# A change to a kernel

A Trainium2 kernel in raw Bass. Each change is traced through the code before it is run; then its result is given, and at the end why.

## The inputs

From the reference program:

~~~python
D_MODEL = 1024
BATCH = 1
SEQ = 1024
DEPTH = 2
DEC_BATCH = 8
DEC_SEQ = 1
PAST_LEN = 1024
PAGE_SIZE = 128
N_MIXERS = 2
N_ATTN_LAYERS = (DEPTH + N_MIXERS - 1) // N_MIXERS
N_RET_LAYERS = DEPTH // N_MIXERS
ATTN_HEAD_DIM = 64
ATTN_HEADS = D_MODEL // ATTN_HEAD_DIM
ATTN_KV_HEADS = 4
WINDOW = 128
ROPE_THETA = 10000.0
RET_KEY_DIM = 256
RET_HEADS = D_MODEL // RET_KEY_DIM
RET_VALUE_DIM = 2 * RET_KEY_DIM
RET_CHUNK = 128
D_FF = 256 * ((8 * D_MODEL // 3 + 255) // 256)
CONV_WIDTH = 3
LN_EPS = 1e-5
GN_EPS = 1e-5
DEEPNORM_ALPHA = (2.0 * DEPTH) ** 0.25
DEEPNORM_BETA = (8.0 * DEPTH) ** -0.25
kernel_name = 'swa_sink_retention_convffn_step'
_drawn_inputs = setup_inputs
def setup_inputs(seed: int = 0) -> dict:
    key = jax.random.key(seed)
    ks = jax.random.split(key, 20)
    def nrm(k, shape, scale):
        return jax.random.normal(k, shape, jnp.float32) * scale
    qkv_dim = (ATTN_HEADS + 2 * ATTN_KV_HEADS) * ATTN_HEAD_DIM
    ret_in_dim = 2 * RET_HEADS * RET_KEY_DIM + 2 * RET_HEADS * RET_VALUE_DIM
    return {
        'x_prompt': nrm(ks[0], (BATCH, SEQ, D_MODEL), 1.0),
        'x_sample': nrm(ks[1], (DEC_BATCH, DEC_SEQ, D_MODEL), 1.0),
        'cache_k_win': nrm(ks[2], (N_ATTN_LAYERS, DEC_BATCH, WINDOW, ATTN_KV_HEADS, ATTN_HEAD_DIM), 1.0),
        'cache_v_win': nrm(ks[3], (N_ATTN_LAYERS, DEC_BATCH, WINDOW, ATTN_KV_HEADS, ATTN_HEAD_DIM), 1.0),
        'state_ret': nrm(ks[4], (N_RET_LAYERS, DEC_BATCH, RET_HEADS, RET_KEY_DIM, RET_VALUE_DIM), 0.1),
        'state_conv': nrm(ks[5], (DEPTH, DEC_BATCH, CONV_WIDTH - 1, D_FF), 1.0),
        'attn_w_qkv': nrm(ks[6], (N_ATTN_LAYERS, D_MODEL, qkv_dim), D_MODEL ** -0.5),
        'attn_sinks': nrm(ks[7], (N_ATTN_LAYERS, ATTN_HEADS), 0.5),
        'attn_w_o': nrm(ks[8], (N_ATTN_LAYERS, ATTN_HEADS * ATTN_HEAD_DIM, D_MODEL), DEEPNORM_BETA * (ATTN_HEADS * ATTN_HEAD_DIM) ** -0.5),
        'ret_w_in': nrm(ks[9], (N_RET_LAYERS, D_MODEL, ret_in_dim), D_MODEL ** -0.5),
        'ret_w_o': nrm(ks[10], (N_RET_LAYERS, RET_HEADS * RET_VALUE_DIM, D_MODEL), DEEPNORM_BETA * (RET_HEADS * RET_VALUE_DIM) ** -0.5),
        'ffn_w_in': nrm(ks[11], (DEPTH, D_MODEL, 2 * D_FF), D_MODEL ** -0.5),
        'ffn_conv_w': nrm(ks[12], (DEPTH, CONV_WIDTH, D_FF), CONV_WIDTH ** -0.5),
        'ffn_conv_b': nrm(ks[13], (DEPTH, D_FF), 0.02),
        'ffn_w_out': nrm(ks[14], (DEPTH, D_FF, D_MODEL), DEEPNORM_BETA * D_FF ** -0.5),
        'ln_mix_g': 1.0 + nrm(ks[15], (DEPTH, D_MODEL), 0.02),
        'ln_mix_b': nrm(ks[16], (DEPTH, D_MODEL), 0.02),
        'ln_ffn_g': 1.0 + nrm(ks[17], (DEPTH, D_MODEL), 0.02),
        'ln_ffn_b': nrm(ks[18], (DEPTH, D_MODEL), 0.02),
    }
def setup_inputs(seed=0):
    import zlib
    import numpy as np
    out = dict(_drawn_inputs(seed))
    spreads = {}
    factors = {'attn_sinks': 46.471, 'ffn_conv_b': 8.0}
    for name, (base, spread) in spreads.items():
        noise = np.random.default_rng([zlib.crc32(name.encode()), seed]).standard_normal(out[name].shape)
        drawn = base * np.exp(spread * noise) if base else spread * noise
        out[name] = __import__('jax').numpy.asarray(drawn.astype(out[name].dtype))
    for name, factor in factors.items():
        out[name] = (out[name] * factor).astype(out[name].dtype)
    return out
~~~

## The kernel

This version passes the check below. Parts that the changes do not touch are left out, as marked.

~~~python
import math
import numpy as np
import concourse.bass as bass
from concourse import mybir
from contextlib import ExitStack
F32 = mybir.dt.float32
F32R = mybir.dt.float32r
ALU = mybir.AluOpType
ACT = mybir.ActivationFunctionType
AXX = mybir.AxisListType.X
P = 128
D = 1024
SEQ = 1024
NS = 8
TOK = SEQ + NS
KT = D // P
NCH = 3
CH = TOK // NCH
HD = 64
NG = 4
GH = 4
W = 128
NB = SEQ // W
# ... lines 24 to 34 left out
RAW = 3
# ... lines 36 to 38 left out
TOP = 229312
# ... lines 40 to 73 left out
def slab_table():
    slot, last = [], []
    for g in range(NG):
        for j in range(5):
            slot.append(j)
            last.append(J["qkv", g, NB] if j < 3 else J["ao", g, 23])
    def ffn(L, perm):
# ... lines 81 to 88 left out
        ends += [J["fin", L, 23]] * 4
        for e in ends:
            slot.append(perm[(len(slot) - n0) % 6])
            last.append(e)
# ... lines 93 to 95 left out
    for h in range(RH):
        for j in range(NT):
            slot.append((0, 1, 2, 5, 3, 4)[j % 6] if h == 0 else j % 4)
            last.append(max(J["p", h, j, ch] for ch in range(NCH)))
    o0 = len(slot)
    for h in range(RH):
        for j in range(4):
            slot.append(j)
            q = 2 * KT + 2 * j + 1
            last.append(J["o", h, q] if h < RH - 1 else J["o3", 0, q])
    f1 = len(slot)
    ffn(1, (4, 5, 0, 1, 2, 3))
    return slot, last, f0, r0, o0, f1
SLOT, LAST, S_F0, S_R, S_O, S_F1 = slab_table()
N_SLABS = len(SLOT)
def due_table():
    due, held = [], {}
    for s in range(N_SLABS):
        due.append(max(due[-1] if due else 0, held.get(SLOT[s], 0)))
        held[SLOT[s]] = LAST[s]
# ... lines 116 to 122 stand in the diff
        seen[p] += 1
        on_pool.append(p)
        nth.append(seen[p])
    return on_pool, nth
LO_POOL, LO_NTH = lo_table()
def f_slab(L, t, kind):
    base = S_F0 if L == 0 else S_F1
    n = t // 2
    return base + (2 * t + kind if t < 4 else 8 + 6 * (n - 2) + 2 + 2 * (t % 2) + kind)
def f_down(L, n):
    base = S_F0 if L == 0 else S_F1
    return base + (8 + 6 * n if n < NBLK - 2 else 62 + 2 * (n - NBLK + 2))
def up_index(L, t, ch):
    return L * FT * NCH + (ch * BATCH + t if t < BATCH else t * NCH + ch)
def evac_table():
    ev, adds, pairs, plain = {}, 0, 0, 0
    for key in JOBS:
        kind = key[0]
        if kind in ("ao", "dn", "fin", "o", "o3"):
            adds += 1
            ev[key] = ("yadd", adds)
        elif kind == "up":
            ev[key] = ("a_in" if key[3] == 0 else "gate", up_index(key[1], key[2], key[4]) + 1)
        elif kind == "p":
# ... lines 147 to 153 left out
EV = evac_table()
def last_square(K, ft):
    return K.ab[:, ft // 3, ft % 3 * CH:(ft % 3 + 1) * CH]
def att_bank(g, q):
    if q < 8:
# ... lines 159 to 170 stand in the diff
        elif kind == "up":
            _, L, t, which, ch = key
            b = 2 * t + which if t < BATCH else 3 * which + ch
        elif kind == "dn":
            b = (6, 7, 0, 1)[key[3] % 4]
        elif kind == "fin":
            b = key[2] % 6
        elif kind == "p":
            i = J[key] - J["p", key[1], *ret_jobs(key[1])[0]]
            b = i % 6 if key[1] == 0 and i < 12 else i % 3
        elif kind == "o":
# ... lines 182 to 184 left out
        bank[key] = b
        before[key] = held.get(b)
# ... lines 187 to 216 left out
SEMS = ("w_mean raw_in0 raw_in1 raw_in2 hi_done lo_pool lo_done jobs x_in0 x_in1 x_in2 x_in3 c_in e_in g_in x_hi x_lo yadd "
        "n_sum n_acc n_mean n_half n_cent n_sq n_sum2 n_var n_std n_inv n_scaled n_dx n_px n_x n_hi n_lo y_out "
        "f_in border a_in conv keep silu gate h_hi h_lo f_out "
        "p_in prod rot plain out_r0 out_r1 out_p0 out_p1").split()
ATT_SEMS = ("table_in turn_in cache_in rope_t v_in v_fp qk back t_hi t_lo score shifted small small2 expd "
            "inv probs pt pt_in heads heads_hi heads_lo kv_out win_out s_sc s_scc "
# ... lines 223 to 226 left out
            "s_out oin0 oin1 oin2 oin3 oin4 oin5").split()
def after(eng, sem, value):
# ... lines 229 to 237 stand in the diff
    return slice(2 * CH + part.start, 2 * CH + part.stop), part
def att_before(g, q):
    same = [r for r in range(q) if att_bank(g, r) == att_bank(g, q)]
    return same[-1] if same else None
# ... lines 242 to 247 left out
def build(nc, A):
    ctx = ExitStack()
    with ctx:
        K = Kit()
        K.A = A
        K.S = {n: ctx.enter_context(nc.semaphore(n)) for n in SEMS}
        K.T = {n: ctx.enter_context(nc.semaphore("a_" + n)) for n in ATT_SEMS}
        K.R = {n: ctx.enter_context(nc.semaphore("r_" + n)) for n in RET_SEMS}
        K.bank = [ctx.enter_context(nc.psum_tensor(f"bank{n}", [P, 512], F32)) for n in range(8)]
        def place(at):
            here = [at]
            def sb(name, shape, dt=F32):
                size = 4 * math.prod(shape[1:])
                t = nc.alloc_sbuf_tensor_at(name, shape, dt, offset=here[0], align_bytes=32)
                here[0] += (size + 31) // 32 * 32
# ... lines 263 to 268 stand in the diff
        K.wl = sb("wl", [P, 6, SLAB], F32R)
        K.xh = sb("xh", [P, KT, TOK], F32R)
        K.xl = sb("xl", [P, KT, TOK], F32R)
        K.y = sb("y", [P, KT, TOK])
        K.ident = sb("ident", [P, P])
        K.ones = sb("ones", [P, P])
        K.gbs = sb("gbs", [P, 4, 2, KT])
        K.eps = sb("eps", [P, 1])
        K.warm = sb("warm", [P, 1])
        K.taps = sb("taps", [P, FT * 4])
        K.past = sb("past", [P, FT, 2, NS])
        K.cout = sb("cout", [P, FT * 10])
        sb = place(REGION)
        K.ab = sb("f_ab", [P, 3, 2 + TOK])
        K.cv = sb("f_cv", [P, 3, CH])
        K.hh = sb("f_hh", [P, 2, 2, TOK], F32R)
# ... lines 285 to 291 stand in the diff
        K.a_vs = sb("a_vs", [NS, HD])
        K.a_qk = sb("a_qk", [P, 2, 384])
        K.a_prob = sb("a_prob", [P, 2, GH, 2 * W])
        K.a_st = sb("a_st", [P, 8, GH])
        K.a_pt = sb("a_pt", [P, 2, GH * W])
        K.a_oh = sb("a_oh", [P, 2, TOK], F32R)
        K.a_ol = sb("a_ol", [P, 2, TOK], F32R)
        K.a_sq = sb("a_sq", [HD, 5, NS])
        K.a_kc = sb("a_kc", [HD, NS, W])
        K.a_vc = sb("a_vc", [P, NS, HD])
        K.a_ss = sb("a_ss", [P, 32])
        K.a_new = sb("a_new", [32, NS + 1])
        K.a_of = sb("a_of", [P, 2, NS])
        K.a_sp = sb("a_sp", [32, W + 1])
        K.a_sst = sb("a_sst", [32, 8])
        K.a_spt = sb("a_spt", [P, 32])
        K.a_dg = sb("a_dg", [32, 32])
        K.a_pn = sb("a_pn", [NS, 32])
        K.mask = sb("mask", [P, 3 * W])
        K.sinkb = sb("sinkb", [P, NG * GH])
        K.sinkc = sb("sinkc", [32, NG])
        K.same = sb("same", [32, NS])
        K.a_t1 = sb("a_t1", [P, 2, 320])
        K.a_t2 = sb("a_t2", [P, 2, 320])
        sb("a_gap", [P, 1024])
        K.a_sm = sb("a_sm", [P, GH, 2 * W])
        K.a_qh = sb("a_qh", [P, 256], F32R)
        K.a_ql = sb("a_ql", [P, 256], F32R)
        K.a_kh = sb("a_kh", [P, KR * W], F32R)
        K.a_kl = sb("a_kl", [P, KR * W], F32R)
        K.cosT = sb("cosT", [P, NB + 1, 32])
        K.sinT = sb("sinT", [P, NB + 1, 32])
        sb = place(REGION)
        K.cosR = sb("cosR", [P, TOK])
        K.sinR = sb("sinR", [P, TOK])
        K.prod = sb("p_prod", [P, 4, CH])
        K.rot = sb("p_rot", [P, 2, 2, CH])
        K.plain = sb("p_plain", [P, 2, CH])
        K.obh = sb("r_obh", [P, 4, W], F32R)
        K.obl = sb("r_obl", [P, 4, W], F32R)
        K.ga = sb("r_ga", [P, RV])
        K.ob = K.ga[:, :].rearrange("p (a n) -> p a n", a=4)
        K.xv = sb("r_xv", [NS, RV])
        K.xu = sb("r_xu", [NS, RV])
        K.xo = sb("r_xo", [P, 4, NS])
        K.xoh = sb("r_xoh", [P, 4, NS], F32R)
        K.xol = sb("r_xol", [P, 4, NS], F32R)
        K.xs = sb("r_xs", [P, 2, NT, NS])
        K.st6 = sb("r_st6", [P, 6])
        K.st = sb("r_st", [P, 8])
        K.xst6 = sb("r_xst6", [NS, 6])
        K.xst = sb("r_xst", [NS, 8])
        K.dec = sb("r_dec", [P, 2, W + 5])
        K.state = sb("r_state", [P, 2, RV])
        K.s0 = sb("r_s0", [P, 2, 2, RV])
        K.vb = sb("r_vb", [P, RV])
        K.cxq = sb("r_cxq", [P, 2, 4, W])
        K.cxv = sb("r_cxv", [P, 4, W])
        K.cxg = sb("r_cxg", [P, 2, 4, W])
        K.kdh = sb("r_kdh", [P, RK], F32R)
        K.kdl = sb("r_kdl", [P, RK], F32R)
        K.inn = sb("r_inn", [P, W])
        K.ih = sb("r_ih", [P, W], F32R)
        K.il = sb("r_il", [P, W], F32R)
        K.qm = sb("r_qm", [P, 2, NS, NS])
        K.k16 = sb("r_k16", [P, 2, NS])
        K.m8 = sb("r_m8", [P, NS, NS])
        sb = place(BASE + 4 * SLAB * (RAW + 4))
        K.sh = sb("r_sh", [P, 2, RV], F32R)
        K.vh = sb("r_vh", [P, RV], F32R)
        K.qkh = sb("r_qkh", [P, 2, W], F32R)
        sb = place(BASE + 4 * SLAB * (RAW + 6 + 4))
        K.sl = sb("r_sl", [P, 2, RV], F32R)
        K.vl = sb("r_vl", [P, RV], F32R)
        K.qkl = sb("r_qkl", [P, 2, W], F32R)
# ... lines 367 to 382 left out
def wait_slab(eng, S, s):
    eng.wait_ge(S["lo_pool"] if LO_POOL[s] else S["lo_done"], LO_NTH[s])
# ... lines 385 to 391 left out
def tensor_engine(pe, K):
    S, T, R, bank = K.S, K.T, K.R, K.bank
    wh, wl, xh, xl, ident = K.wh, K.wl, K.xh, K.xl, K.ident
# ... lines 395 to 417 left out
    def mean(u):
        b = bank[ln_bank(u)[0]]
        pe.wait_ge(S["n_sum"], u + 1)
        if u == 0:
            pe.wait_ge(K.T["table_in"], 80)
        after(pe, S["n_cent"], u)
        pe.matmul(b[:, 0:CH], K.ones[:, :], K.ms[:, :], start=True, stop=True).then_inc(S["n_mean"], 1)
# ... lines 425 to 431 left out
    def last_var():
        b = bank[ln_bank(11)[0]]
        pe.wait_ge(S["n_cent"], 12)
# ... lines 435 to 440 left out
    def attention(g):
        last = g == NG - 1
# ... lines 443 to 446 left out
        def project(b):
# ... lines 448 to 456 left out
            if last and b == NB:
                pe.wait_ge(S["yadd"], 24 * g + 3)
# ... lines 459 to 480 left out
        def scores(b):
# ... lines 482 to 485 left out
            if b >= 1:
                pe.wait_ge(T["shifted"], GH * (NB * g + b))
# ... lines 488 to 500 left out
        def turn_probs(b):
# ... lines 502 to 504 left out
            for t in range(0 if b else 1, 2):
                for h in range(GH):
                    for half in range(2):
                        r, at = slice(HD * half, HD * half + HD), HD * (GH * t + h)
                        mm = pe.transpose(bank[5 + half][:, at:at + HD], K.a_prob[r, b % 2, h, t * W:(t + 1) * W], ident[r, r])
            mm.then_inc(T["pt"], 1)
        def values(b):
# ... lines 512 to 517 stand in the diff
                    mm = pe.matmul(bank[7][HD * odd:HD * odd + HD, 0:2 * W], K.a_v[:, (b - t if own_first(b) else b - 1 + t) % VR, :],
                                   K.a_pt[:, t, :].rearrange("p (j h n) -> p j h n", j=2, h=2)[:, :, odd, :],
                                   start=(t == first), stop=(t == 1))
            mm.then_inc(T["heads"], 1)
        def sample_scores():
            pe.wait_ge(T["t_lo"], (2 * NB + 1) * (g + 1))
# ... lines 524 to 531 stand in the diff
            pe.matmul(bank[2][0:32, W:W + 1], ident[0:32, 0:32], K.a_new[:, NS:NS + 1], start=True, stop=True)\
                .then_inc(T["s_tr"], 1)
        def sample_turn_probs():
# ... lines 535 to 539 left out
            pe.matmul(bank[6][0:NS, 0:32], K.same[:, :], K.a_dg[:, :], start=True, stop=True).then_inc(T["s_pt"], 1)
# ... lines 541 to 546 left out
        def down(q0, q1):
            for q in range(q0, q1):
                ch, ft = divmod(q, KT)
                if q == 0:
                    wait_slab(pe, S, 5 * g + 3)
                    wait_slab(pe, S, 5 * g + 4)
                if ft == 0:
                    pe.wait_ge(T["heads_lo"], NB * g + min(NB, ((ch + 1) * CH - 1) // W + 1))
                if q == 2 * KT:
# ... lines 556 to 563 stand in the diff
                c, f = columns(ch), slice(ft * P, (ft + 1) * P)
                accumulate(pe, out, [(wh[:, 3 + k, f], wl[:, 3 + k, f], K.a_oh[:, k, c], K.a_ol[:, k, c]) for k in range(2)])\
                    .then_inc(S["jobs"], 1)
        for t in range(NB + 1):
            project(t)
            if t >= 2:
# ... lines 570 to 575 stand in the diff
                values(t - 4)
            if t >= 3:
                turn_probs(t - 3)
            if last and t == NB - 1:
                down(0, 4)
        if last:
            down(6, 8)
            turn(NB)
            values(NB - 3)
# ... lines 585 to 596 stand in the diff
            values(NB - 1)
# ... lines 598 to 606 stand in the diff
        values(NB - 3)
        scores(NB - 1)
        turn_probs(NB - 2)
        down(4, 8)
# ... lines 611 to 613 left out
        sample_turn()
        down(8, 12)
        values(NB - 1)
        sample_turn_probs()
        down(12, 14)
        sample_values()
        down(14, 24)
# ... lines 621 to 625 left out
    def ffn_batch(L, u):
        tiles = [(t, kind) for t in range(BATCH) for kind in range(2)]
        n_halved = 3 if L == 0 else 0
        for half in range(2):
            pe.wait_ge(S["n_lo"], 2 * u + half + 1)
            for t, kind in tiles[:n_halved]:
                if half == 0:
                    wait_slab(pe, S, f_slab(L, t, kind))
# ... lines 634 to 646 stand in the diff
        for ch in range(1, NCH):
            pe.wait_ge(S["n_lo"], 2 * (u + ch) + 2)
            for t, kind in tiles:
                ffn_up(L, t, kind, ch)
    def ffn_tile(L, t, u=None):
        for kind in range(2):
            for ch in range(NCH):
                ffn_up(L, t, kind, ch)
            if u is not None and (t == FT - 2 or kind == 0):
                mean(u + 2 * (t - FT + 2) + kind)
    def ffn_down(L, n):
# ... lines 658 to 660 left out
        pe.wait_ge(S["h_lo"], max(up_index(L, t, NCH - 1) for t in (2 * n, 2 * n + 1)) + 1)
        for q in range(24):
            key = ("dn", L, n, q)
            ft, ch = divmod(q, NCH)
            free(key)
            c, f = columns(ch), slice(ft * P, (ft + 1) * P)
            accumulate(pe, bank[BANK[key]][:, 0:CH],
                       [(wh[:, SLOT[s + k], f], wl[:, SLOT[s + k], f], K.hh[:, n % 2, k, c], K.hl[:, n % 2, k, c])
                        for k in range(2)]).then_inc(S["jobs"], 1)
    def ffn_last(L, q):
        ch, ft = divmod(q, KT)
        n = NBLK - 2
        key = ("fin", L, q)
# ... lines 674 to 681 left out
        accumulate(pe, bank[BANK[key]][:, 0:CH],
                   [(wh[:, SLOT[s + k], f], wl[:, SLOT[s + k], f], K.hh[:, (n + k // 2) % 2, k % 2, c],
                     K.hl[:, (n + k // 2) % 2, k % 2, c]) for k in range(4)]).then_inc(S["jobs"], 1)
    def last_chunks(job, u):
# ... lines 686 to 718 left out
    def ret_project(h, j, ch):
        if ch == 0:
            wait_slab(pe, S, S_R + NT * h + j)
        up_job(("p", h, j, ch), S_R + NT * h + j, ch)
    def ret_batch(u):
        for n, (j, ch) in enumerate(ret_jobs(0)):
            if n < 15 and j == 0:
                if ch == 0:
                    wait_slab(pe, S, S_R)
# ... lines 728 to 757 left out
        for key in jobs:
# ... lines 759 to 819 left out
        for half in range(2):
# ... lines 821 to 857 left out
    for g in range(NG):
# ... lines 859 to 865 left out
def scalar_engine(act, K):
    A, S, T, R, bank = K.A, K.S, K.T, K.R, K.bank
    xh, y = K.xh, K.y
    split = [0]
    def split_hi(s):
        act.wait_ge(S[f"raw_in{s % RAW}"], 16 * (s // RAW) + 16)
# ... lines 872 to 884 stand in the diff
            split_hi(s)
        split[0] += n
    def split_upto(job, end=N_SLABS):
        while split[0] < end and DUE[split[0]] <= job:
# ... lines 889 to 898 stand in the diff
        b = bank[ln_bank(u)[1]]
        act.wait_ge(S["n_var"], u + 1)
        act.activation(b[:, 0:CH], b[:, 0:CH], ACT.Sqrt, bias=K.eps[:, 0:1]).then_inc(S["n_std"], 1)
    def normal(u, half, n0=0, n1=4):
        c, L = columns(u % NCH), u // NCH
        act.wait_ge(S["n_scaled"], 2 * u + half + 1)
        for k in range(4 * half + n0, 4 * half + n1):
            a = act.activation(y[:, k, c], y[:, k, c], ACT.Identity, bias=K.gbs[:, L, 1, k:k + 1], scale=K.gbs[:, L, 0, k:k + 1])
# ... lines 907 to 911 left out
    def tile_square(ft):
        act.wait_ge(S["yadd"], EV["fin", 1, 2 * KT + ft][1])
        if ft == 0:
            act.wait_ge(S["keep"], 2 * FT)
            act.wait_ge(S["conv"], 6 * FT * NCH)
        act.activation(last_square(K, ft), y[:, ft, columns(2)], ACT.Square).then_inc(S["n_sq"], 1)
    def last_root():
        b = bank[ln_bank(11)[0]]
        act.wait_ge(S["n_var"], 12)
        act.activation(b[:, 0:CH], b[:, 0:CH], ACT.Sqrt, bias=K.eps[:, 0:1]).then_inc(S["n_std"], 1)
    def last_normal(half):
        c, _ = last_columns(half)
        for k in range(LAST_SPLIT[0] if half else KT):
            if k % 4 == 0:
                act.wait_ge(S["n_scaled"], 23 + 2 * half + k // 4)
            a = act.activation(y[:, k, c], y[:, k, c], ACT.Identity, bias=K.gbs[:, LN_1FFN, 1, k:k + 1],
# ... lines 928 to 933 left out
    def attention(g):
        last = g == NG - 1
        def v_in(b):
            act.wait_ge(S["jobs"], J["qkv", g, b])
# ... lines 938 to 952 left out
        def exps(b):
# ... lines 954 to 957 left out
            for h in range(GH):
                act.activation(K.a_prob[:, b % 2, h, k0:], K.a_sm[:, h, k0:], ACT.Exp, bias=K.a_st[:, 2, h:h + 1],
                               accum_out=K.a_st[:, 4, h:h + 1])
            act.activation(K.a_st[:, 5, :], K.a_st[:, 3, :], ACT.Exp).then_inc(T["expd"], 1)
        def pt_in(b):
# ... lines 963 to 965 left out
            for half in range(2):
                turned = K.a_pt[:, first:, :].rearrange("p t (h a n) -> p t h a n", h=GH, a=2)[:, :, :, half, :]
                a = act.activation(turned, bank[5 + half][:, GH * HD * first:].rearrange("p (t h n) -> p t h n", h=GH, n=HD),
                                   ACT.Copy)
            a.then_inc(T["pt_in"], 1)
        def heads_hi(b):
            act.wait_ge(T["heads"], NB * g + b + 1)
            if b == 0 and g:
                act.wait_ge(S["jobs"], J["ao", g - 1, 23])
# ... lines 975 to 979 left out
        for t in range(NB + 2):
# ... lines 981 to 984 left out
            if g == 0 and t == 4:
                split_next(2)
            if t >= 1:
                t_hi(t - 1)
            if t >= 4:
                heads_hi(t - 4)
            if last and t == NB + 1:
                pt_in(t - 3)
            if t >= 2:
                exps(t - 2)
            if t >= 3 and not (last and t == NB + 1):
# ... lines 996 to 1002 left out
        def sample_exp():
            act.wait_ge(T["s_mx"], 3 * g + 3)
            act.activation(K.a_sp[:, :], bank[2][0:32, 0:W + 1], ACT.Exp, bias=K.a_sst[:, 2:3], scale=HD ** -0.5,
                           accum_out=K.a_sst[:, 4:5])
            act.activation(K.a_sst[:, 5:6], K.a_sst[:, 3:4], ACT.Exp).then_inc(T["s_ex"], 1)
        if last:
            act.wait_ge(T["expd"], NB * (g + 1))
            squares(0)
            heads_hi(NB - 2)
            sample_exp()
            act.activation(K.warm[:, :], K.eps[:, :], ACT.Sqrt)
            act.wait_ge(S["g_in"], 64)
# ... lines 1015 to 1021 left out
        else:
# ... lines 1023 to 1029 left out
            act.wait_ge(S["jobs"], J["ao", g, 23])
# ... lines 1031 to 1049 left out
    def ffn(L, u):
        if L == 0:
            act.wait_ge(T["kv_out"], 64 * NG)
# ... lines 1053 to 1109 left out
        key = ("p", h, j, ch)
# ... lines 1111 to 1208 left out
        for key in jobs:
            if key[0] == "p":
                project(*key[1:])
    def period(i):
# ... lines 1213 to 1247 left out
        if h == RH - 1 and live:
            split_upto(J[FILL[i][3][-1]], S_F1)
        fill(FILL[i][4])
        if FILL[i][4]:
            split_upto(J[FILL[i][4][-1]], S_F1)
        if i == NI + 1:
            split_upto(J[FILL[i][3][-1]], S_F1 + 2)
# ... lines 1255 to 1259 left out
    for g in range(NG):
        attention(g)
    squares(1)
# ... lines 1263 to 1285 left out
def vector_engine(dve, K):
    S, T, R, bank = K.S, K.T, K.R, K.bank
    xh, xl, y, ident = K.xh, K.xl, K.y, K.ident
# ... lines 1289 to 1296 stand in the diff
        dve.tensor_tensor(K.wl[:, SLOT[s], :], K.raw[:, s % RAW, :], K.wh[:, SLOT[s], :].bitcast(F32), ALU.subtract)\
           .then_inc(S["lo_done"], 1)
    def split_upto(job, end=N_SLABS):
        while split[0] < end and DUE[split[0]] <= job:
            if not LO_POOL[split[0]]:
                split_lo(split[0])
            split[0] += 1
    def add(key):
        kind = key[0]
        if kind in ("ao", "fin", "o", "o3"):
            ch, ft = divmod(key[-1], KT)
        else:
            ft, ch = divmod(key[-1], NCH)
        b = att_bank(*key[1:]) if kind == "ao" else BANK[key]
        t = y[:, ft, columns(ch)]
        dve.wait_ge(S["jobs"], J[key])
        if kind == "ao" and key[1] == 0 or kind == "dn" and key[2] == 0 or kind == "o" and key[1] == 0:
            dve.scalar_tensor_tensor(t, t, ALPHA, bank[b][:, 0:CH], ALU.mult, ALU.add).then_inc(S["yadd"], 1)
        else:
            dve.tensor_tensor(t, bank[b][:, 0:CH], t, ALU.add).then_inc(S["yadd"], 1)
    def every(t):
        return t.rearrange("p (a n) -> p a n", a=1).to_broadcast([P, KT, CH])
    def centre(u):
        c = columns(u % NCH)
        dve.wait_ge(S["n_mean"], u + 1)
        dve.tensor_tensor(y[:, :, c], y[:, :, c], every(bank[ln_bank(u)[0]][:, 0:CH]), ALU.subtract).then_inc(S["n_cent"], 1)
    def sum2(u):
        sq = K.sq
        dve.wait_ge(S["n_sq"], u + 1)
        dve.tensor_tensor(sq[:, 0:4, :], sq[:, 0:4, :], sq[:, 4:8, :], ALU.add).then_inc(S["n_half"], 1)
        dve.wait_ge(S["n_half"], u + 1)
        dve.tensor_tensor(sq[:, 0:2, :], sq[:, 0:2, :], sq[:, 2:4, :], ALU.add).then_inc(S["n_sum2"], 1)
# ... lines 1329 to 1332 left out
    def scale(u, halves=range(2)):
        b, c = bank[ln_bank(u)[1]], columns(u % NCH)
        dve.wait_ge(S["n_inv"], u + 1)
        for half in halves:
            k = slice(4 * half, 4 * half + 4)
            dve.tensor_tensor(y[:, k, c], y[:, k, c], b[:, 0:CH].rearrange("p (a n) -> p a n", a=1).to_broadcast([P, 4, CH]),
                              ALU.mult).then_inc(S["n_scaled"], 1)
    def normal_lo(u, halves=range(2)):
        c = columns(u % NCH)
        for half in halves:
# ... lines 1343 to 1349 left out
    def attention(g):
        last = g == NG - 1
        def rope(b):
# ... lines 1353 to 1365 left out
            dve.scalar_tensor_tensor(a2[:, :, 0, :], src[:, :, 1, :], -1.0, sn.to_broadcast([m, 5, 32]),
                                     ALU.mult, ALU.mult).then_inc(T["rope_t"], 1)
        def t_lo(b):
# ... lines 1369 to 1374 left out
            else:
                dve.wait_ge(T["back"], (NB + 1) * (g + 1))
                dve.tensor_copy(K.a_sq[:, :, :], bank[2][0:HD, 0:5 * NS].rearrange("p (a n) -> p a n", a=5))\
                   .then_inc(T["t_lo"], 1)
        def shift(b):
            dve.wait_ge(T["score"], NB * g + b + 1)
            if (g, b) == (0, 0):
                dve.wait_ge(T["table_in"], 16 * 5)
            after(dve, T["expd"], NB * g + b)
            k0 = 0 if b else W
            m0 = W if own_first(b) else 0
            st = K.a_st
            for h in range(GH):
                dve.tensor_tensor_reduce(out=K.a_sm[:, h, k0:], in0=bank[3 + h % 2][:, (h // 2) * 256 + k0:(h // 2) * 256 + 256],
                                         in1=K.mask[:, m0 + k0:m0 + 2 * W], scale=HD ** -0.5, scalar=LN_BIG, op0=ALU.add,
                                         op1=ALU.max, accum_out=st[:, 0, h:h + 1]).then_inc(T["shifted"], 1)
            dve.wait_ge(T["shifted"], GH * (NB * g + b + 1))
            sk = K.sinkb[:, g * GH:(g + 1) * GH]
            dve.tensor_tensor(st[:, 1, :], st[:, 0, :], sk, ALU.max).then_inc(T["small"], 1)
            dve.wait_ge(T["small"], 3 * (NB * g + b) + 1)
            dve.tensor_scalar(st[:, 2, :], st[:, 1, :], -1.0, None, ALU.mult).then_inc(T["small"], 1)
            dve.tensor_tensor(st[:, 3, :], sk, st[:, 1, :], ALU.subtract).then_inc(T["small"], 1)
# ... lines 1397 to 1402 left out
        def heads_lo(b):
# ... lines 1404 to 1408 left out
                                      K.a_oh[r, :, b * W:(b + 1) * W].bitcast(F32), ALU.subtract)
# ... lines 1410 to 1417 stand in the diff
            sst, skc = K.a_sst, K.sinkc[:, g:g + 1]
            dve.wait_ge(T["s_tr"], g + 1)
            dve.reduce_max(sst[:, 0:1], bank[2][0:32, 0:W + 1], AXX).then_inc(T["dchain"], 1)
            dve.wait_ge(T["dchain"], 4 * g + 1)
            dve.tensor_scalar(sst[:, 1:2], sst[:, 0:1], HD ** -0.5, skc, ALU.mult, ALU.max).then_inc(T["s_mx"], 1)
            dve.wait_ge(T["s_mx"], 3 * g + 1)
            dve.tensor_scalar(sst[:, 2:3], sst[:, 1:2], -1.0, None, ALU.mult).then_inc(T["s_mx"], 1)
            dve.tensor_tensor(sst[:, 3:4], skc, sst[:, 1:2], ALU.subtract).then_inc(T["s_mx"], 1)
        def sample_probs():
# ... lines 1427 to 1432 left out
            dve.tensor_scalar(K.a_sp[:, :], K.a_sp[:, :], sst[:, 7:8], None, ALU.mult).then_inc(T["dchain"], 1)
            dve.wait_ge(T["dchain"], 4 * g + 4)
            dve.tensor_scalar(K.a_dg[:, :], ident[0:32, 0:32], K.a_sp[:, W:W + 1], None, ALU.mult).then_inc(T["s_p"], 1)
        def sample_probs_copy():
            dve.wait_ge(T["s_pt"], g + 1)
            dve.tensor_copy(K.a_spt[:, :], bank[5][:, 0:32]).then_inc(T["s_ptc"], 1)
            dve.tensor_copy(K.a_pn[:, :], bank[6][0:NS, 0:32]).then_inc(T["s_ptc"], 1)
# ... lines 1440 to 1449 left out
                                bank[2][0:HD, 0:32].rearrange("p (j h b) -> p h j b", j=2, h=2)[:, h, :, :]).then_inc(T["s_of"], 1)
# ... lines 1451 to 1456 stand in the diff
            rope(t)
            if t >= 2:
                shift(t - 2)
            if t >= 1:
                t_lo(t - 1)
            if g == 0 and t < 2:
# ... lines 1463 to 1468 stand in the diff
                heads_lo(t - 4)
            if last and t == NB - 1:
                add_y(0, 4)
        if last:
# ... lines 1473 to 1492 stand in the diff
            sample_heads()
            sample_heads_split()
            scale(0, (1,))
            add_y(16, 18)
# ... lines 1497 to 1505 stand in the diff
        add_y(0, 2)
        inverse(NB - 2)
        add_y(2, 4)
        heads_lo(NB - 3)
        shift(NB - 1)
        add_y(4, 6)
        inverse(NB - 1)
        add_y(6, 8)
        sample_copy()
        heads_lo(NB - 2)
        sample_shift()
        add_y(8, 10)
        sample_probs()
        add_y(10, 12)
# ... lines 1520 to 1527 stand in the diff
        a, v = K.ab[:, t % 3, :], K.cv[:, cv_of(t, ch), :]
        c0, m = ch * CH, CH if ch < NCH - 1 else CH - NS
# ... lines 1530 to 1535 left out
        x = dve.tensor_scalar(v[:, 0:m], a[:, c0:c0 + m], tap(0), tap(3), ALU.mult, ALU.add)
        if m < CH:
            x = dve.tensor_scalar(v[:, m:CH], K.past[:, t, 0, :], tap(0), tap(3), ALU.mult, ALU.add)
        x.then_inc(S["conv"], 1)
        dve.wait_ge(S["conv"], 3 * i + 1)
        x = dve.scalar_tensor_tensor(v[:, 0:m], a[:, c0 + 1:c0 + 1 + m], tap(1), v[:, 0:m], ALU.mult, ALU.add)
        if m < CH:
            x = dve.scalar_tensor_tensor(v[:, m:CH], K.past[:, t, 1, :], tap(1), v[:, m:CH], ALU.mult, ALU.add)
        x.then_inc(S["conv"], 1)
        dve.wait_ge(S["conv"], 3 * i + 2)
        dve.scalar_tensor_tensor(v[:, :], a[:, c0 + 2:c0 + 2 + CH], tap(2), v[:, :], ALU.mult, ALU.add).then_inc(S["conv"], 1)
        if ch == NCH - 1:
            dve.tensor_copy(K.cout[:, 10 * t:10 * t + 10], a[:, SEQ:TOK + 2]).then_inc(S["keep"], 1)
    def gate(L, t, ch):
# ... lines 1550 to 1553 left out
        dve.tensor_tensor(v, v, bank[BANK["up", L, t, 1, ch]][:, 0:CH], ALU.mult).then_inc(S["gate"], 1)
    def ffn_tile(L, t):
# ... lines 1556 to 1559 left out
        if L == 1 and t >= FT - 2:
            centre(9 + 2 * (t - FT + 2))
        for ch in range(NCH):
            gate(L, t, ch)
        if L == 1 and t == FT - 2:
            centre(10)
        if t % 2 == 0:
            split_upto(J["up", L, t, 1, 2])
    def ffn(L, u):
# ... lines 1569 to 1575 stand in the diff
        gate(L, 0, 0)
        conv(L, 1, 0)
# ... lines 1578 to 1605 left out
        for ft in range(KT):
            add(("fin", L, ft))
            if ft == 3:
                split_upto(J["up", L, FT - 1, 1, 2])
        if L == 0:
            last_chunks(lambda q: ("fin", L, q), u + 3)
# ... lines 1612 to 1634 left out
    def rotate(n):
# ... lines 1636 to 1640 left out
        for m, (x, t) in enumerate(((even, K.cosR), (odd, K.sinR), (odd, K.cosR), (even, K.sinR))):
            dve.tensor_tensor(K.prod[:, m, :], x, t[:, c], ALU.mult).then_inc(S["prod"], 1)
# ... lines 1643 to 1668 left out
    def rows(i):
# ... lines 1670 to 1675 left out
        dve.scalar_tensor_tensor(K.kdl[:, :], bank[4][:, 0:RK], K.dec[:, h % 2, W:W + 1], K.kdh[:, :].bitcast(F32),
                                 ALU.mult, ALU.subtract).then_inc(R["k_lo"], 1)
    def decayed(i):
        dve.wait_ge(R["inner"], i + 1)
        dve.tensor_tensor(K.inn[:, :], bank[4][:, 2 * W:3 * W], K.dec[:, i // NB % 2, 0:W], ALU.mult).then_inc(R["inn"], 1)
# ... lines 1681 to 1689 left out
    def update(i, j):
# ... lines 1691 to 1693 left out
        if n:
            dve.scalar_tensor_tensor(K.state[:, j, :], K.state[:, j, :], K.dec[:, h % 2, W + 3:W + 4], bank[5][:, :],
                                     ALU.mult, ALU.add).then_inc(R["state"], 1)
# ... lines 1697 to 1699 left out
    def outer(i):
        dve.wait_ge(R["decay"], i + 1)
        dve.wait_ge(R["vb"], 16 * i + 16)
        for j in range(2):
            dve.scalar_tensor_tensor(K.s0[:, i % 2, j, :], K.vb[:, :], K.k16[:, j, i % NB:i % NB + 1], K.s0[:, i % 2, j, :],
                                     ALU.mult, ALU.add).then_inc(R["outer"], 1)
    def masks(h):
# ... lines 1707 to 1712 left out
        dve.tensor_scalar(K.k16[:, :, :], K.xs[:, h % 2, 2:4, :], RK ** -0.5, None, ALU.mult).then_inc(R["masks"], 1)
        dve.wait_ge(R["masks"], h + 1)
    def norm(i):
# ... lines 1716 to 1721 left out
        dve.tensor_scalar(K.st[:, 2:3], K.st[:, 1:2], d[:, W + 1:W + 2], EPS, ALU.mult, ALU.add).then_inc(R["small"], 1)
    def norm_rest(i):
# ... lines 1724 to 1727 left out
        dve.tensor_scalar(K.st[:, 5:6], K.st[:, 4:5], d[:, W + 2:W + 3], None, ALU.mult).then_inc(R["small"], 1)
# ... lines 1729 to 1731 left out
        dve.tensor_scalar(K.ga[:, :], bank[6][:, :], K.st[:, 0:1], K.st[:, 5:6], ALU.subtract, ALU.mult).then_inc(R["ga"], 1)
# ... lines 1733 to 1754 left out
    def sample_gated(h):
# ... lines 1756 to 1758 left out
        dve.tensor_tensor(K.xo[:, :, :], bank[3][:, 0:4 * NS].rearrange("p (a n) -> p a n", a=4), K.xs[:, h % 2, 8:12, :],
                          ALU.mult).then_inc(R["xo"], 1)
# ... lines 1761 to 1764 left out
        for key in jobs:
# ... lines 1766 to 1826 left out
    def fin(n0, n1):
# ... lines 1828 to 1844 left out
    for half in range(2):
# ... lines 1846 to 1850 left out
        for k in (slice(0, 4), slice(4, 8)):
            dve.tensor_tensor(y[:, k, c], y[:, k, c], r.rearrange("p (a n) -> p a n", a=1).to_broadcast([P, 4, CH // 2]),
                              ALU.mult).then_inc(S["n_scaled"], 1)
    c = last_columns(1)[0]
    dve.wait_ge(S["n_scaled"], 26)
    for k in range(*LAST_SPLIT):
        x = dve.tensor_scalar(y[:, k, c], y[:, k, c], K.gbs[:, LN_1FFN, 0, k:k + 1], K.gbs[:, LN_1FFN, 1, k:k + 1],
                              ALU.mult, ALU.add)
    x.then_inc(S["n_dx"], 1)
def pool_engine(pool, K):
    S, T, R = K.S, K.T, K.R
    def split_lo(s):
        pool.wait_ge(S["hi_done"], s + 1)
        pool.tensor_tensor(K.wl[:, SLOT[s], :], K.raw[:, s % RAW, :], K.wh[:, SLOT[s], :].bitcast(F32), ALU.subtract)\
            .then_inc(S["lo_pool"], 1)
    def attention(g):
        def key(q):
            return "ao", g, q
# ... lines 1869 to 1880 left out
        def probs(b):
            pool.wait_ge(T["inv"], NB * g + b + 1)
            k0 = 0 if b else W
            pool.tensor_tensor(K.a_prob[:, b % 2, :, k0:], K.a_prob[:, b % 2, :, k0:],
                               K.a_st[:, 7, :].rearrange("p (h a) -> p h a", a=1).to_broadcast([P, GH, 2 * W - k0]),
# ... lines 1886 to 1913 stand in the diff
            i = (KT - 1) * (u + ch) + ft
            pool.wait_ge(S["yadd"], EV[key(KT * ch + ft)][1])
            if ft == 1:
                after(pool, S["n_mean"], u + ch)
                x = pool.tensor_tensor(K.ms[:, :], K.y[:, 0, c], K.y[:, 1, c], ALU.add)
            else:
                pool.wait_ge(S["n_acc"], i - 1)
                x = pool.tensor_tensor(K.ms[:, :], K.ms[:, :], K.y[:, ft, c], ALU.add)
            x.then_inc(S["n_acc"], 1)
            if ft == KT - 1:
                pool.wait_ge(S["n_acc"], i)
                pool.sem_inc(S["n_sum"], 1)
    def all_sums(key, u):
        for ch in range(NCH):
            sums(key, u, ch, 1, KT)
# ... lines 1929 to 1933 left out
    def border(L):
        pool.wait_ge(S["n_lo"], 12 * L + 2)
        if L == 0:
            pool.wait_ge(T["kv_out"], 64 * NG)
        pool.memset(K.ab[:, :, 0:2], 0.0).then_inc(S["border"], 1)
    def ffn(L):
        for ch in range(NCH):
            for t in range(BATCH):
                h_lo(L, t, ch)
        for t in range(BATCH, FT):
            if L == 1 and t == FT - 2:
                all_sums(lambda q: ("dn", 1, NBLK - 3, q % KT * NCH + q // KT), 9)
            for ch in range(NCH):
# ... lines 1947 to 1954 left out
        for key in jobs:
# ... lines 1956 to 2018 left out
def sync_engine(sp, K):
    A, S, T, R = K.A, K.S, K.T, K.R
    loaded = [0]
    def slabs_to(n):
        for s in range(loaded[0], min(n, N_SLABS)):
            if s >= RAW:
                wait_slab(sp, S, s - RAW)
            sp.dma_start(K.raw[:, s % RAW, :], A["w"][s]).then_inc(S[f"raw_in{s % RAW}"], 16)
# ... lines 2027 to 2030 left out
    def ffn_rows_out(L):
        sp.wait_ge(S["keep"], FT * (L + 1))
        sp.wait_ge(S["conv"], 3 * FT * NCH * (L + 1))
# ... lines 2034 to 2036 left out
    def caches(g):
        after(sp, T["s_o"], g)
        kcg = A["kcache"][g]
        sp.dma_start(K.a_kc[:, :, :], kcg).then_inc(T["cache_in"], 16)
# ... lines 2041 to 2174 left out
    sp.wait_ge(S["h_lo"], FT * NCH)
# ... lines 2176 to 2194 left out
    for half in range(2):
        sp.wait_ge(S["n_x"], 19 + half)
        y_out(slice(4 * half, 4 * half + 4), columns(0))
    for half in range(2):
# ... lines 2199 to 2209 left out
def tables():
    f = np.float32
    pos = np.concatenate([np.arange(SEQ), np.full(NS, SEQ)]).astype(f)
    half = HD // 2
# ... lines 2214 to 2237 left out
    return {
# ... lines 2239 to 2241 left out
        "same": np.tile(eye, (GH, 1)),
        "m8": np.repeat(eye[None], P, axis=0),
    }
def kernel(**inputs):
# ... lines 2246 to 2250 left out
    qkv, wo = a["attn_w_qkv"][0], a["attn_w_o"][0]
# ... lines 2252 to 2325 left out
~~~

## The check

Each version is built for the chip and then run in the instruction-level simulator with its race detector on. The run must end, and the outputs must be finite and agree with the reference within bounds. A version can fail by a data race, a semaphore race, a deadlock, NaN or inf, wrong values, a read of memory that it has not written, or a refusal by the build. The simulator fills memory that was never written with NaN and refuses most reads of bytes that still belong to an earlier tile.

## Change 1, to the kernel above

~~~diff
--- before.py
+++ after.py
@@ -116,7 +116,7 @@
     return due
 DUE = due_table()
 def lo_table():
-    mine = set(range(5, 26)) | {S_R + j for j in range(2, 6)} | {S_F1 + j for j in range(2, 6)}
+    mine = set(range(5, 18)) | set(range(20, 26)) | {S_R + j for j in range(2, 6)} | {S_F1 + j for j in range(2, 6)}
     on_pool, nth, seen = [], [], [0, 0]
     for s in range(N_SLABS):
         p = s in mine
@@ -159,12 +159,12 @@
         return q % 2
     if g < NG - 1:
         return (0, 1, 3, 4)[q % 4]
-    return 5 if q == 23 else (0, 1, 3)[(q - 8) % 3]
+    return q % 2 if q < 12 else {22: 5, 23: 2}.get(q, (3, 0, 1)[q % 3])
 def bank_table():
     bank, before, held = {}, {}, {}
     for n, key in enumerate(JOBS):
         kind = key[0]
-        if kind == "qkv" or (kind == "ao" and key[1:] < (NG - 1, 8)):
+        if kind == "qkv" or (kind == "ao" and key[1:] < (NG - 1, 12)):
             continue
         if kind == "ao":
             b = att_bank(key[1], key[2])
@@ -229,9 +229,12 @@
     if value > 0:
         eng.wait_ge(sem, value)
 def ln_bank(u):
-    return (3, 4) if u == 0 else (6, 7)
+    return (7, 4) if u == 0 else (7, 7) if u < 3 else (6, 7)
 LAST_SPLIT = (3, 5)
 S_LAST = N_SLABS - 4
+S_AO = 5 * NG - 2
+def row_means(s):
+    return s - S_LAST + 2 if s >= S_LAST else s - S_AO if S_AO <= s < S_AO + 2 else None
 SUM_TILES = 6
 def last_columns(half):
     part = slice(half * CH // 2, (half + 1) * CH // 2)
@@ -263,6 +266,7 @@
                 assert here[0] <= TOP, (name, here[0])
                 return t
             return sb
+        K.wm = nc.alloc_sbuf_tensor_at("row_means", [P, 6], F32, offset=TOP, align_bytes=32)
         sb = place(BASE)
         K.raw = sb("raw", [P, RAW, SLAB])
         K.wh = sb("wh", [P, 6, SLAB], F32R)
@@ -285,7 +289,6 @@
         K.hl = sb("f_hl", [P, 2, 2, TOK], F32R)
         K.ms = sb("n_ms", [P, CH])
         K.sq = sb("n_sq", [P, KT, CH])
-        K.wm = sb("f_wm", [P, 4])
         sb = place(REGION)
         K.a_v = sb("a_v", [P, VR, HD])
         K.a_vf = sb("a_vf", [P, HD])
@@ -512,6 +515,8 @@
             pe.wait_ge(T["pt_in"], NB * g + b + 1)
             if b >= 1:
                 pe.wait_ge(T["heads_lo"], NB * g + b)
+            elif last:
+                pe.wait_ge(S["n_cent"], 3)
             first = 0 if b else 1
             for t in range(first, 2):
                 for odd in range(2):
@@ -524,8 +529,8 @@
             pe.wait_ge(T["shifted"], GH * NB * (g + 1))
             pe.wait_ge(T["cache_in"], 32 * (g + 1))
             for b in range(NS):
-                pe.matmul(bank[4][:, b:32:NS], K.a_kc[:, b, :], K.a_sq[:, 0:4, b], start=True, stop=True)
-            pe.matmul(bank[4][0:32, 32:32 + NS], K.a_sq[:, 0:4, :], K.a_sq[:, 4, :], start=True, stop=True).then_inc(T["s_sc"], 1)
+                pe.matmul(bank[3][:, b:32:NS], K.a_kc[:, b, :], K.a_sq[:, 0:4, b], start=True, stop=True)
+            pe.matmul(bank[3][0:32, 32:32 + NS], K.a_sq[:, 0:4, :], K.a_sq[:, 4, :], start=True, stop=True).then_inc(T["s_sc"], 1)
         def sample_turn():
             pe.wait_ge(T["s_scc"], 3 * g + 3)
             pe.transpose(bank[2][0:32, 0:W], K.a_ss[:, :], ident[:, :])
@@ -556,8 +561,8 @@
                     pe.wait_ge(T["s_ol"], g + 1)
                 if last and q in (0, 1, 4):
                     pe.wait_ge(T["rope_t"], (NB + 1) * g + (NB + 1 if q == 4 else NB - 1 + q))
-                if last and q == 10:
-                    pe.wait_ge(S["n_cent"], 1)
+                if last and q == 12:
+                    pe.wait_ge(T["s_scc"], 3 * g + 3)
                 if att_before(g, q) is not None:
                     pe.wait_ge(S["yadd"], 24 * g + att_before(g, q) + 1)
                 out = bank[att_bank(g, q)][:, 0:CH]
@@ -570,6 +575,8 @@
                 scores(t - 2)
             if t >= 1:
                 turn(t - 1)
+            if last and 1 <= t <= 3:
+                mean(t - 1)
             if last and t == NB:
                 down(4, 6)
             if t >= 4:
@@ -585,12 +592,10 @@
             scores(NB - 1)
             turn_probs(NB - 2)
             down(8, 10)
-            pe.wait_ge(T["shifted"], GH * NB * (g + 1))
-            mean(0)
             sample_scores()
             values(NB - 2)
+            sample_turn()
             down(10, 12)
-            sample_turn()
             var(0)
             turn_probs(NB - 1)
             down(12, 14)
@@ -598,9 +603,7 @@
             sample_turn_probs()
             down(14, 16)
             sample_values()
-            down(16, 20)
-            mean(1)
-            down(20, 24)
+            down(16, 24)
             return
         turn(NB)
         down(0, 4)
@@ -634,13 +637,11 @@
                 up_half(("up", L, t, kind, 0), f_slab(L, t, kind), 0, half)
                 if half == 0 and (t, kind) == (0, 1):
                     var(u + 1)
-                if half == 1 and (t, kind) == (0, 0):
-                    mean(u + 2)
         for t, kind in tiles[n_halved:]:
             ffn_up(L, t, kind, 0)
             if (t, kind) == (0, 0):
                 var(u + 1)
-            if (t, kind) == (0, 1):
+            if (t, kind) == (0, 1) and L == 1:
                 mean(u + 2)
             if (t, kind) == (2, 1):
                 var(u + 2)
@@ -872,13 +873,17 @@
         after(act, S["jobs"], DUE[s])
         if s == S_F1:
             act.wait_ge(R["out_"], NI)
-        if s < S_LAST:
+        n = row_means(s)
+        if n is None:
             act.activation(K.wh[:, SLOT[s], :], K.raw[:, s % RAW, :], ACT.Copy).then_inc(S["hi_done"], 1)
             return
-        n = s - S_LAST
+        if n < 2:
+            act.wait_ge(S["w_mean"], 2 * n + 2)
+            act.activation(K.wh[:, SLOT[s], :], K.raw[:, s % RAW, :], ACT.Identity, bias=K.wm[:, n:n + 1]).then_inc(S["hi_done"], 1)
+            return
         act.activation(K.sq[:, :, :].rearrange("p a n -> p (a n)")[:, 0:SLAB], K.raw[:, s % RAW, :], ACT.Identity, scale=-1.0 / D,
                        accum_out=K.wm[:, n:n + 1]).then_inc(S["w_mean"], 1)
-        act.wait_ge(S["w_mean"], n + 1)
+        act.wait_ge(S["w_mean"], n + 3)
         act.activation(K.wh[:, SLOT[s], :], K.raw[:, s % RAW, :], ACT.Identity, bias=K.wm[:, n:n + 1]).then_inc(S["hi_done"], 1)
     def split_next(n):
         for s in range(split[0], split[0] + n):
@@ -889,10 +894,11 @@
             split_next(1)
     def squares(u):
         c = columns(u % NCH)
-        if u < 9:
+        if 3 <= u < 9:
             act.wait_ge(S["n_cent"], u + 1)
         else:
-            act.wait_ge(S["yadd"], EV["fin", 1, KT * (u % NCH) + KT - 1][1])
+            job = KT * (u % NCH) + KT - 1
+            act.wait_ge(S["yadd"], EV[("ao", NG - 1, job) if u < 3 else ("fin", 1, job)][1])
         after(act, S["n_var"], u)
         act.activation(K.sq[:, :, :], y[:, :, c], ACT.Square).then_inc(S["n_sq"], 1)
     def root(u):
@@ -1289,8 +1295,8 @@
     split = [0]
     def split_lo(s):
         dve.wait_ge(S["hi_done"], s + 1)
-        if s >= S_LAST:
-            n = s - S_LAST
+        n = row_means(s)
+        if n is not None:
             dve.scalar_tensor_tensor(K.wl[:, SLOT[s], :], K.raw[:, s % RAW, :], K.wm[:, n:n + 1],
                                      K.wh[:, SLOT[s], :].bitcast(F32), ALU.add, ALU.subtract).then_inc(S["lo_done"], 1)
             return
@@ -1410,8 +1416,8 @@
             a.then_inc(T["heads_lo"], 1)
         def sample_copy():
             dve.wait_ge(T["s_sc"], g + 1)
-            dve.tensor_copy(K.a_ss[:, :], bank[4][:, 0:32]).then_inc(T["s_scc"], 1)
-            dve.tensor_tensor(K.a_new[:, 0:NS], bank[4][0:32, 32:32 + NS], K.same[:, :], ALU.mult).then_inc(T["s_scc"], 1)
+            dve.tensor_copy(K.a_ss[:, :], bank[3][:, 0:32]).then_inc(T["s_scc"], 1)
+            dve.tensor_tensor(K.a_new[:, 0:NS], bank[3][0:32, 32:32 + NS], K.same[:, :], ALU.mult).then_inc(T["s_scc"], 1)
             dve.wait_ge(T["s_scc"], 3 * g + 2)
             dve.reduce_sum(K.a_new[:, NS:NS + 1], K.a_new[:, 0:NS], AXX).then_inc(T["s_scc"], 1)
         def sample_shift():
@@ -1451,6 +1457,12 @@
         def add_y(q0, q1):
             for q in range(q0, q1):
                 add(("ao", g, q))
+        def weight_mean(s):
+            n = row_means(s)
+            dve.wait_ge(S[f"raw_in{s % RAW}"], 16 * (s // RAW) + 16)
+            dve.reduce_sum(K.wm[:, n:n + 1], K.raw[:, s % RAW, :], AXX).then_inc(S["w_mean"], 1)
+            dve.wait_ge(S["w_mean"], 2 * n + 1)
+            dve.tensor_scalar(K.wm[:, n:n + 1], K.wm[:, n:n + 1], -1.0 / D, None, ALU.mult).then_inc(S["w_mean"], 1)
         for t in range(NB + 1):
             if t >= 3:
                 inverse(t - 3)
@@ -1463,6 +1475,10 @@
                 x_lo(2 + t)
             if g == 0 and t in (4, 5):
                 split_lo(t - 1)
+            if last and t in (1, 2):
+                split_lo(S_AO + t - 1)
+            if last and 2 <= t <= 4:
+                centre(t - 2)
             if last and t == NB:
                 add_y(4, 6)
             if t >= 4:
@@ -1473,20 +1489,19 @@
             inverse(NB - 2)
             add_y(6, 8)
             t_lo(NB)
+            shift(NB - 1)
             heads_lo(NB - 3)
-            shift(NB - 1)
-            centre(0)
+            sample_copy()
             inverse(NB - 1)
+            sample_shift()
             add_y(8, 10)
-            sample_copy()
-            sample_shift()
             sum2(0)
-            add_y(10, 12)
             heads_lo(NB - 2)
             sample_probs()
+            add_y(10, 12)
             inverse_root(0)
+            sample_probs_copy()
             add_y(12, 13)
-            sample_probs_copy()
             scale(0, (0,))
             heads_lo(NB - 1)
             add_y(13, 16)
@@ -1497,9 +1512,7 @@
             normal_lo(0, (0,))
             add_y(18, 20)
             normal_lo(0, (1,))
-            add_y(20, 22)
-            centre(1)
-            add_y(22, 24)
+            add_y(20, 24)
             sum2(1)
             return
         t_lo(NB)
@@ -1520,8 +1533,12 @@
         heads_lo(NB - 1)
         sample_probs_copy()
         add_y(12, 14)
+        if g == NG - 2:
+            weight_mean(S_AO)
         sample_heads()
         sample_heads_split()
+        if g == NG - 2:
+            weight_mean(S_AO + 1)
         add_y(14, 24)
     def conv(L, t, ch):
         n, i = L * FT + t, up_index(L, t, ch)
@@ -1569,7 +1586,8 @@
         dve.wait_ge(S["f_in"], 32 * (L + 1))
         inverse_root(u + 1)
         scale(u + 1)
-        centre(u + 2)
+        if L == 1:
+            centre(u + 2)
         normal_lo(u + 1)
         conv(L, 0, 0)
         sum2(u + 2)
@@ -1886,28 +1904,21 @@
                                ALU.mult).then_inc(T["probs"], 1)
         for t in range(NB + 3):
             if t >= 3:
-                if t == NB + 1 and g == NG - 1:
-                    sums(key, 0, 0, 4, 6)
-                if t == NB + 2 and g == NG - 1:
-                    sums(key, 0, 0, 6, KT)
                 probs(t - 3)
             if t <= NB:
                 add_rope(t)
-            if t == NB and g == NG - 1:
-                sums(key, 0, 0, 1, 4)
+            if t < NCH and g == NG - 1:
+                sums(lambda q: ("ao", NG - 2, q), 0, t, 1, KT)
         if g < NG - 1:
             for s in range(5 * g + 5, 5 * g + 10):
-                split_lo(s)
+                if LO_POOL[s]:
+                    split_lo(s)
         else:
-            sums(key, 0, 1, 1, 4)
             split_lo(20)
             split_lo(21)
-            sums(key, 0, 1, 4, KT)
             pool.wait_ge(S["n_lo"], 2)
-            split_lo(22)
-            split_lo(23)
-            sums(key, 0, 2, 1, KT)
-            split_lo(24)
+            for s in range(22, 25):
+                split_lo(s)
     def sums(key, u, ch, f0, f1):
         c = columns(ch)
         for ft in range(f0, f1):
~~~

### Trace

1. The hunks in order.
   - `lo_table`: slabs 18 and 19 leave GpSimd's set.
   - `att_bank`, `bank_table`: last-group output banks; the threshold moves from 8 to 12.
   - `ln_bank`: (7,4) for u=0, (7,7) for u=1,2. `S_AO`=18, and `row_means` is new.
   - `K.wm`: now [P,6] at `TOP`.
   - `values`: waits `n_cent` 3. `sample_scores` and `sample_copy` move to bank 3.
   - `down`: q=10 wait dropped, q=12 wait on `s_scc` added.
   - PE: `mean(0..2)` at t=1..3 of group 3; `mean(u + 2)` dropped for L=0; `sample_turn` moves earlier.
   - ACT: `split_hi` and `squares` take new waits.
   - DVE: `weight_mean`, `split_lo(18/19)`, early `centre`, reordered tail.
   - Pool: sums over `("ao", NG - 2, q)` at t=0..2; fewer splits.

2. Arithmetic. Is centring before group 3's output is added still a layer norm? `centre(0..2)` removes the mean of alpha·x plus groups 0..2. Slabs 18 and 19 get bias `-sum/D` per row, so every row of the last `w_o` slice sums to zero over its outputs. Hi is raw+wm rounded, and lo is `ALU.add, ALU.subtract`, that is raw+wm minus hi. Group 3 therefore adds nearly zero mean, and `squares` after its additions sees centred data. The values hold.

3. `K.wm` space. 229312 + 24 = 229336, below 224 KiB = 229376; placed buffers stop at `TOP`. The old home in the FFN overlay would have shared bytes with attention buffers; this one does not.

4. `w_mean` counts. DVE brings it to 1, 2 for n=0 and 3, 4 for n=1. ACT waits 2n+2, i.e. 2 and 4. For `S_LAST`, n=2..5: the increments give 5..8, and the waits `n + 3` are 5..8. ACT's own increments follow its wait for 4, so no count mixes. DVE's in-place `tensor_scalar` waits 2n+1.

5. Raw slots. Slab 18 sits in slot 0, and `weight_mean` waits 16·6+16 = 112. That load waits for lo of 15, which Pool does at the end of group 2. Slab 19 (slot 1) waits for lo of 16. Slab 21 overwrites slot 0 only after `lo_done` of 18, which follows `reduce_sum` on DVE. Could DVE stall at `weight_mean` in the tail of group 2? Pool needs hi of 15, whose `DUE` is a qkv job of that group. ACT's place for that split is among left-out lines; nothing printed forms a cycle.

6. Does `split_lo(18)` at DVE t=1 stall? It needs hi of 18: job `ao` 2,23 and `w_mean` 2, both earlier. In the old code Pool split 18 and 19 before `add_rope(0)` of group 3, so ACT must already produce those hi parts without group 3's rope. Pool order 15,16,17,20,21 and DVE order 18,19 match ascending `LO_NTH`. DVE's starting index for `split_upto` is set in left-out lines; if it lay below 18, the two slabs would be repeated. This stays unseen.

7. Early means. Pool t=0 sums chunk 0 after `yadd` of `ao` 2,7; PE `mean(0)` at t=1 writes bank 7. Is a heads read of group 2 still there? PE's `down` chunk 2 of group 2 waited `heads_lo` for all eight blocks, so bank 7 is free. Pool t=1 waits `n_mean` 1, reached at PE t=1. PE `mean(1)` at t=2 waits `n_cent` 1, from DVE's `centre(0)` at t=2 after `rope(2)`, `shift(0)`, `t_lo(1)`, whose PE inputs precede `mean(1)`. At t=3 `mean(2)` needs `centre(1)`, likewise. `values(0)` at t=4 waits `n_cent` 3 from `centre(2)` at DVE t=4, before `heads_lo(0)`. No cycle.

8. Does `add(("ao",3,0))` read `centre`'s bytes on the same engine without a wait? The Trainium skill's Vector page says the drain does not make such a read safe. The add waits on its job; PE issued that after `values(0)` waited `n_cent` 3, so the order passes through semaphores.

9. `K.ms` in attention: 12416+4128+16512+16512 puts it at REGION+49568, to 50944. Attention buffers before `a_gap` total 46816+256·VR, and the gap runs 4096 bytes on; for VR from 1 to 10 it covers `ms`. `K.sq` overlaps `a_sm` and the q/k parts. `squares(0)` waits `expd` for all blocks, which follows `shift(7)` after `t_lo(NB)`, so those readers are done.

10. Last-group banks: q<12 alternates 0,1; 12→3, 13→0, 14→1, …, 21→3, 22→5, 23→2. Bank 3 holds sample scores until `s_scc` 3g+2; q=12 waits for 3g+3, one past that. Before them, `sample_scores` waits all `shifted`. Bank 5 at q=22 follows `sample_values`, which needs copied probabilities (its wait is left out, but q=16 waits `s_ol`, downstream of those copies). Bank 2 at q=23 follows the same `s_ol`, after `sample_heads` read it. `add` uses `att_bank`, and `held` ends with 19, 20, 23, 21, 22 on banks 0, 1, 2, 3, 5, so FFN tiles inherit the right predecessors.

11. Bank 4 for `var(0)`: `shift(7)` was its last reader, and PE waited `shifted` in `sample_scores`. Bank 7 for `var(1)`: PE waited `heads_lo` of block 7 at chunk 2. `var(2)` in bank 7 has the same bank as before. The L=0 `mean(u + 2)` and `centre(u + 2)` vanish together, and L=1 keeps both.

12. Tail deadlock check. PE: `scores(7)`, `turn_probs(6)`, `down(8,10)`, `sample_scores`, `values(6)`, `sample_turn`, `down(10,12)`, `var(0)`. DVE: `shift(7)`, `heads_lo(5)`, `sample_copy`, `inverse(7)`, `sample_shift`, `add_y(8,10)`, `sum2(0)`. `values(6)` needs `heads_lo(5)`: before `sample_copy`. `sample_turn` needs `sample_copy`: available. `down(10)` needs the add of 8: after `sample_shift`, which needs only `sample_turn`. `var(0)` needs `sum2(0)`, which needs `squares(0)`; ACT waits `yadd` 80 from `add_y(6,8)`, already done. Next, q=13 needs the add of 10, done before `inverse_root(0)`. `sample_probs_copy` needs `sample_turn_probs`, which precedes q=15's wait for the add of 12. Every wait finds its producer.

13. `squares(1)` and `squares(2)` wait `yadd` for `ao` 3,15 and 3,23, plus `n_var`; `sum2(1)` follows `add_y(20,24)`. These closed without trouble.

14. No printed line fails. The riskiest new access is bank 7's mean before `values(0)`, closed by `pe.wait_ge(S["n_cent"], 3)`. Residual doubt lies in the left-out placement of ACT's splits and DVE's starting slab index. The forecast is a pass.

Verdict before the run: it passes the check (chance of passing: 77 in 100).

### Result

The version passed the check. It also gave the right result on a Trainium2 chip.

## Why change 1 passed

A near version failed with a data race:

~~~text
RaceCondition: Single-core race (core 0)
WRITE(n_sq_69) without proper synchronization with prior op READ(a_qh_98) which is PE instruction #2464, but this WRITE is only synchronized with PE instructions through #2457.
Prior Instruction I-4006 :  PE Matmult out=[dt.float32@bank3_set:[[512, 128], [1, 256]]] in=[dt.float32r@a_kl_101_set:[[384, 64], [1, 256]], dt.float32r@a_qh_98_set:[[256, 64], [1, 128]]] start_tensor_calc=False stop_tensor_calc=False tile_size=(64, 128) tile_position=(0, 0) 
[cut]
~~~

From that version to this one:

~~~diff
--- before.py
+++ after.py
@@ -993,6 +993,4 @@
             if t >= 1:
                 t_hi(t - 1)
-            if last and t == NB + 1:
-                squares(0)
             if t >= 4:
                 heads_hi(t - 4)
@@ -1016,4 +1014,5 @@
         if last:
             act.wait_ge(T["expd"], NB * (g + 1))
+            squares(0)
             heads_hi(NB - 2)
             sample_exp()
@@ -1493,9 +1492,9 @@
             shift(NB - 1)
             heads_lo(NB - 3)
-            sum2(0)
             sample_copy()
             inverse(NB - 1)
             sample_shift()
             add_y(8, 10)
+            sum2(0)
             heads_lo(NB - 2)
             sample_probs()
~~~

The easiest place to break was the start of `squares(0)`. `K.sq` lies over `a_sm` and the q/k parts. Before the change `squares` waited `n_cent`, and DVE ran `centre(0)` after `shift(NB - 1)`. The change replaces that wait with the `yadd` of output 7, value 80, which `add_y(6, 8)` supplies. On PE `down(6, 8)` precedes `scores(NB - 1)`, so the new wait alone says nothing about the last score matmuls.

What keeps it right is `act.wait_ge(T["expd"], NB * (g + 1))` directly before `squares(0)`. That count comes from `exps` of all eight blocks. The last one depends on `shift(NB - 1)`, which waits `T["score"]` for the last block.

The near version called `squares(0)` inside the loop at t == NB + 1, ahead of the last `exps`. Its message names `WRITE(n_sq_69)` against a PE matmul reading `a_qh` and `a_kl` into bank 3, with the write synchronized with PE only through #2457 and the reader at #2464. The printed part names no writing engine; DVE's `sum2(0)` comes after `shift(NB - 1)`, which waited for the last scores, so the code points to ACT's `squares(0)`. That is a score matmul, likely of block 7 (the message names no block). The deciding rule, that a write over bytes that another engine reads needs proper synchronization with that read, comes from the message; the missing order from the code.

The trace in hindsight. Step 9 decided it: it placed `K.sq` over the q/k buffers and closed the reuse with the `expd` wait, the line that the near version also had but ran `squares(0)` ahead of. Its byte sums recount: 49568, 50944 and 46816+256·VR. The `w_mean` values in step 4, the `yadd` 80 in step 12 and the banks in step 10 recount too. Step 14 called bank 7 the riskiest access, while the near run failed at `K.sq`. Steps 5 and 6 left the place of ACT's splits and DVE's starting slab open, step 9 rested on an unprinted VR, and step 10 on an unseen wait. The pass settles these doubts for the simulator, and the correct chip result shows that run sound.

To carry over. When a change replaces the wait before a write into a buffer that overlays others, check that some remaining wait still follows the last reader of every overlaid buffer, as `expd` does here for the last score matmuls.
